# A change to a kernel

A Trainium2 kernel in raw Bass. Each change is traced through the code before it is run; then its result is given, and at the end why.

## The inputs

From the reference program:

~~~python
D_MODEL = 2048
BATCH = 1
SEQ = 256
DEPTH = 1
CHUNK = 64
Q_BLOCK = 128
N_BRANCH = 3
D_RNN = D_MODEL // 2
N_RNN_BLOCKS = 8
RNN_BLOCK = D_RNN // N_RNN_BLOCKS
CONV_WIDTH = 4
LRU_C = 8.0
N_HEADS = 8
HEAD_DIM = 128
D_ATTN = N_HEADS * HEAD_DIM
D_POOL = D_MODEL // 2
POOL_WINDOWS = (2, 4, 8, 16)
N_POOL_GROUPS = 4
POOL_GROUP = D_POOL // N_POOL_GROUPS
D_FF = ((-(-8 * D_MODEL // 3) + 255) // 256) * 256
NORM_EPS = 1e-6
IN_SIZES = (D_RNN, D_RNN, D_ATTN, D_ATTN, D_ATTN, N_HEADS, D_POOL, N_BRANCH * D_MODEL)
D_IN = D_RNN * 2 + D_ATTN * 3 + N_HEADS + D_POOL + N_BRANCH * D_MODEL
MIX_DIM = D_MODEL
RWKV_HEAD = 64
RWKV_DIM = MIX_DIM // 2
RWKV_HEADS = RWKV_DIM // RWKV_HEAD
RWKV_DECAY_LORA = max(32, int(round(1.8 * RWKV_DIM ** 0.5 / 32)) * 32)
RWKV_AAA_LORA = max(32, int(round(1.8 * RWKV_DIM ** 0.5 / 32)) * 32)
RWKV_MV_LORA = max(32, int(round(0.6 * RWKV_DIM ** 0.5 / 32)) * 32)
RWKV_GN_EPS = RWKV_HEAD * 1e-5
RWKV_L2_EPS = 1e-12
GDN_HEAD = 128
def setup_inputs(seed=0):
    out = dict(first_inputs(seed))
    for name, value in second_inputs(seed + 1).items():
        if name != "x":
            out[name + "_2"] = value
    return out
def setup_inputs(seed=0):
    import zlib
    import numpy as np
    out = dict(_drawn_inputs(seed))
    spreads = {}
    factors = {'b_rg': 37.67,
     'b_ig': 23.467,
     'rwkv_w_up_2': 8.0,
     'rwkv_a0_2': 3.591,
     'rwkv_k_k_2': 11.164,
     'rwkv_k_a_2': 2.701,
     'rwkv_r_k_2': 3.451,
     'rwkv_ln_w_2': 2.86,
     'rwkv_ln_b_2': 8.0,
     'gdn_norm_w_2': 3.067}
    for name, (base, spread) in spreads.items():
        noise = np.random.default_rng([zlib.crc32(name.encode()), seed]).standard_normal(out[name].shape)
        drawn = base * np.exp(spread * noise) if base else spread * noise
        out[name] = __import__('jax').numpy.asarray(drawn.astype(out[name].dtype))
    for name, factor in factors.items():
        out[name] = (out[name] * factor).astype(out[name].dtype)
    return out
~~~

## The kernel

This version passes the check below. Parts that the changes do not touch are left out, as marked.

~~~python
from contextlib import ExitStack
import concourse.bass as bass
from concourse import mybir
F32 = mybir.dt.float32
F32R = mybir.dt.float32r
ALU = mybir.AluOpType
ACT = mybir.ActivationFunctionType
AX_X = mybir.AxisListType.X
P = 128
T = 256
D = 2048
KT = D // P
NT = 8
H = 8
# ... lines 15 to 18 left out
KB = 1024
# ... lines 20 to 24 left out
        self.strips, self.bodies, self.sources = strips, bodies, sources
        ring, hi = self.ring, self.hi
        self.per = sum(n for n, _ in strips)
        self.base = before.base + before.per * before.bodies if before else 0
# ... lines 29 to 33 left out
        at = 0
# ... lines 35 to 47 left out
def build(nc, a, out):
    ctx = ExitStack()
    with ctx:
        base = -(-nc.sbuf_base // 64) * 64
        RING, XO, HHO, HLO, HO = base, base + 48 * KB, base + 64 * KB, base + 80 * KB, base + 96 * KB
        WO = base + 112 * KB
        CO = WO + 80 * KB
        used = {}
        def at(name, shape, off, dt=F32):
            return nc.alloc_sbuf_tensor_at(name, shape, dt, offset=off)
        const_at = [CO]
        def const(name, shape, dt=F32):
            n = 4
            for s in shape[1:]:
                n *= s
            t = at(name, shape, const_at[0], dt)
            const_at[0] += -(-n // 32) * 32
            assert const_at[0] <= nc.sbuf_usable_end, name
            return t
# ... lines 67 to 69 left out
        def bank(b):
            return psum[:, b, :]
# ... lines 72 to 82 left out
        U = {0: at("u_in", [P, KT, T], HO), 1: at("u_ffn", [P, KT, T], WO + 32 * KB)}
# ... lines 84 to 91 left out
        TO = WO + 48 * KB
# ... lines 93 to 101 left out
        gated_sum = at("gated_sum", [P, 2, CN], TO + 24 * KB)
        Fh = at("ffn_hi", [P, FT, T], HO, F32R)
        Fl = at("ffn_lo", [P, FT, T], HO + FT * KB, F32R)
# ... lines 105 to 113 stand in the diff
        ssq = const("sum_squares", [P, 2, 4])
        ssq2 = const("sum_squares_gained", [P, 2, 4])
        rcol, rcol1 = const("rstd_col", [P, 2]), const("rstd_col_final1", [P, 2])
        lam8 = const("lam8", [P, NT])
# ... lines 118 to 130 stand in the diff
        w_rg = at("w_rg_s", [P, NT, P], WO + 24 * KB)
# ... lines 132 to 138 stand in the diff
        groups = [[("g_mix", 16), ("conv_w", 32), ("conv_b", 8), ("b_rg", 8), ("b_ig", 8), ("lru_lambda", 8),
# ... lines 140 to 144 left out
        for g in groups:
            spans.append((ncols, sum(k for _, k in g)))
            for n, k in g:
                col[n] = ncols
# ... lines 149 to 157 stand in the diff
                                                     chunk_masks[:, 7, :], chunk_masks[:, 8, :])
# ... lines 159 to 164 stand in the diff
        CH = 64
# ... lines 166 to 182 left out
        kk, rw_tmp, bonus = slot("kk", HO), slot("rw_scratch", HO + 8 * KB), slot("bonus", HHO + 8 * KB)
# ... lines 184 to 196 left out
        y_rw = Vw
# ... lines 198 to 204 stand in the diff
        GU = (16, 64)
        x_gc, xt_gc = slot("gd_x_chunks", TO + 4 * KB, GU), slot("gd_xt_chunks", R2, GU)
# ... lines 207 to 212 left out
        o_g, o_sq = slot("gd_o", HO + 8 * KB), slot("gd_o_sq", TO)
# ... lines 214 to 219 left out
        def bc(m, n):
            return m[:].unsqueeze(1).to_broadcast([P, n, P])
# ... lines 222 to 235 stand in the diff
# ... lines 236 to 238 left out
        def step(name):
            e, k = step_of[name]
            made[e] += 1
            assert made[e] == k, name
            return step_sem[e]
        def at_step(name):
            e, k = step_of[name]
            return step_sem[e], k
        sems = {}
        def S(name):
            if name not in sems:
                sems[name] = sem(name)
            return sems[name]
# ... lines 252 to 254 left out
        par_landed = sem("params_landed")
# ... lines 256 to 263 left out
        ffn_silu, ffn_up, ffn_turned, rows_read, col_ready = (
# ... lines 265 to 267 left out
        mw_landed, mix_tables = sem("mixer_weights_landed"), sem("mixer_tables_built")
# ... lines 269 to 274 left out
        f_rows = sem("f_rows")
# ... lines 276 to 334 left out
            def settle(ins):
                n[0] += 1
                ins.then_inc(chain[name], 1)
                e.wait_ge(chain[name], n[0])
            return settle
        def loops(e, g, body, last=None):
# ... lines 341 to 349 left out
        def _(sp):
# ... lines 351 to 356 left out
            for g, tile in zip(groups, rows):
                r = 0
                for n, k in g:
# ... lines 360 to 365 left out
                    elif n == "rwkv_mu_2":
                        sp.dma_start(tile[r + 26:r + 27, 0:32], src[26 * P:3360].rearrange("(r c) -> r c", r=1)).then_inc(par_landed, 16)
                        sp.dma_start(tile[r:r + 26, :], src[0:26 * P].rearrange("(r c) -> r c", c=P)).then_inc(par_landed, 16)
# ... lines 369 to 372 left out
                    sp.dma_start(tile[r:r + k, :], src).then_inc(par_landed, 16)
# ... lines 374 to 380 stand in the diff
            def load(g, i, j0=0, j1=None):
                for j, src in list(enumerate(g.sources(i)))[j0:j1]:
                    wait(sp, chunks_used, g.chunk(i, j) - g.ring + 1)
                    sp.dma_start(raw[j % g.ring][:], src).then_inc(landed[j % g.ring], 16)
            def loads(g, last=None):
                loops(sp, g, lambda i: load(g, i), last)
            load(in1, 0, j0=4)
# ... lines 388 to 394 stand in the diff
# ... lines 395 to 398 left out
            sp.dma_start(gain_row[:], a["g_final"].unsqueeze(0).to_broadcast([P, D])).then_inc(gain_landed, 16)
# ... lines 400 to 439 left out
        def _(gp):
# ... lines 441 to 446 stand in the diff
                             pattern=[[-1, P]], channel_multiplier=1).then_inc(consts, 1)
            gp.affine_select(out=causal[:], in_=causal[:], compare_op=ALU.is_ge, fill=NEG, base=0,
                             pattern=[[-1, P]], channel_multiplier=1).then_inc(consts, 1)
# ... lines 450 to 452 left out
            for g, w in enumerate((2, 4, 8, 16)):
                for t in range(w - 1):
                    last = gp.memset(recip_cnt[:, g, t:t + 1], 1.0 / (t + 1))
            last.then_inc(mix_tables, 1)
# ... lines 457 to 473 stand in the diff
# ... lines 474 to 491 left out
            gp.wait_ge(chunks_used, dn1.end)
# ... lines 493 to 498 stand in the diff
            gp.wait_ge(S("rw_gram"), 20)
            gp.memset(state[:], 0.0).then_inc(S("rw_state"), 1)
            for half in range(2):
                hs = slice(4 * half, 4 * half + 4)
                for o, g, base, cm in ((0, x_g, -1, 1), (1, aqk, 0, -1)):
                    v = g[:].rearrange("p (c h) n -> p c h n", c=2)[:, :, hs, :]
                    gp.wait_ge(S("gd_gam"), 2 * half + o + 1)
                    gp.affine_select(out=v, in_=v, compare_op=ALU.is_ge, fill=0.0, base=base, pattern=[[0, 2], [0, 4], [-cm, P]],
                                     channel_multiplier=cm).then_inc(S("gd_gam_masked"), 1)
# ... lines 508 to 511 left out
        def _(pe):
# ... lines 513 to 520 left out
            tr(bank(0)[:, 0:KT], g_rows[:], ident[0:KT, 0:KT]).then_inc(g_turned, 1)
            def first_turn(q):
                pe.wait_ge(x_piece[q], 16)
                wait(pe, n_u, q - 1)
# ... lines 525 to 531 stand in the diff
# ... lines 532 to 677 left out
# ... lines 678 to 684 stand in the diff
# ... lines 685 to 730 left out
# ... lines 731 to 736 stand in the diff
                wait(pe, sc_exp, h - 1)
                s = bank(4 + h % 2)
                for t in range(2):
# ... lines 740 to 747 stand in the diff
# ... lines 748 to 808 left out
            def sums_of_heads(o, cols, src):
# ... lines 810 to 818 stand in the diff
                for n in range(n0, n1):
                    last = mm(bank(b0 + (n - n0) // 2)[:, (n % 2) * T:(n % 2 + 1) * T], m[:], src[:, n, :], start=(n % 2 == 0),
                              stop=True, skip_group_check=True)
                return last
            def token_scalars():
                pe.wait_ge(*at_step("g_out"))
                pe.wait_ge(*at_step("gd_cum"))
                pe.wait_ge(*at_step("gd_beta"))
                once = ident[0:2 * H, 0:2 * H].rearrange("p (h r) -> p h r", r=2)[:, :, 0]
                for c in range(2):
                    tk = slice(c * P, (c + 1) * P)
# ... lines 830 to 833 left out
            def in2_body(i):
                j = 0
                for s in range(2):
                    wait(pe, strips_out, in2.strip(i, s) - 1)
                    for c in range(4):
# ... lines 839 to 857 left out
                        if i == 3 and j == 0:
# ... lines 859 to 868 stand in the diff
                            head_sums(rw_tmp, 4, head_ones).then_inc(step("rk_sum"), 1)
# ... lines 870 to 881 stand in the diff
                tk = slice(cp * P, (cp + 1) * P)
# ... lines 883 to 939 left out
            for k in range(5):
# ... lines 941 to 947 left out
# ... lines 948 to 954 stand in the diff
                        tk = slice(c * P, (c + 1) * P)
# ... lines 956 to 1047 left out
            for k in range(5):
# ... lines 1049 to 1054 left out
                elif k == 2:
# ... lines 1056 to 1062 stand in the diff
                        tk = slice(c * P, (c + 1) * P)
# ... lines 1064 to 1071 left out
                    turn_v(0)
# ... lines 1073 to 1089 stand in the diff
                pe.wait_ge(S("gd_x_out"), 10 + b + 1)
# ... lines 1091 to 1127 left out
            def outputs():
                pe.wait_ge(S("gd_vn"), 1)
                for h in range(H):
# ... lines 1131 to 1134 left out
                    last = mm(b[:, o + P:o + T], v_new[:, h, :], aqk[:, 8 + h, :], start=False, stop=True, skip_group_check=True)
# ... lines 1136 to 1146 stand in the diff
# ... lines 1147 to 1149 left out
        def _(act):
# ... lines 1151 to 1387 left out
            A(gb[:], row_sums[:], ACT.Exp).then_inc(step("gd_eg_rows"), 1)
            act.wait_ge(*at_step("kk"))
            A(rw_tmp[:], kk[:], ACT.Square).then_inc(step("kk_sq"), 1)
# ... lines 1391 to 1395 left out
# ... lines 1396 to 1402 stand in the diff
            A(kk[:], cum[:], ACT.Exp).then_inc(step("e_plus"), 1)
# ... lines 1404 to 1410 left out
# ... lines 1411 to 1417 stand in the diff
# ... lines 1418 to 1420 left out
            for cp in range(2):
                for m, dst in enumerate((at_tok, bt_tok)):
                    act.wait_ge(S("rw_tok"), 4 * cp + m + 1)
                    A(dst[:, cp, :], psum[:, 2 * m:2 * m + 2, :].rearrange("p b n -> p (b n)"), ACT.Copy).then_inc(S("rw_ab_tok_out"), 1)
# ... lines 1425 to 1479 left out
            for m in range(4):
# ... lines 1481 to 1487 stand in the diff
# ... lines 1488 to 1491 left out
            act.wait_ge(S("gd_xt_made"), 1)
# ... lines 1493 to 1503 left out
            for b in range(4):
# ... lines 1505 to 1511 stand in the diff
# ... lines 1512 to 1526 left out
        def _(dve):
# ... lines 1528 to 1586 left out
            def softplus_series(tmp, w2, res):
                settle(V.tensor_scalar(res, w2, 1.0 / 17, None, ALU.mult))
                for m in range(15, 1, -2):
                    settle(V.scalar_tensor_tensor(res, res, 1.0 / m, w2, ALU.add, ALU.mult))
                settle(V.scalar_tensor_tensor(res, res, 1.0, tmp, ALU.add, ALU.mult))
# ... lines 1592 to 1597 left out
            def softplus_end(z, tmp, res):
                settle(V.tensor_scalar(tmp, z, 0.0, None, ALU.max))
                settle(V.scalar_tensor_tensor(res, res, 2.0, tmp, ALU.mult, ALU.add))
            def softplus(n, z, e, tmp, w2, res, meanwhile=None):
# ... lines 1602 to 1604 left out
# ... lines 1605 to 1610 stand in the diff
                    V.tensor_tensor(dst[:, bass.ds(i * 8 + s * 4, 4), :], pair(s % 2), rstds(), ALU.mult).then_inc(strips_out, 1)
# ... lines 1612 to 1634 left out
            def pool_level(w, src, dst, n0):
                V.tensor_tensor(dst[:, n0:, w:], src[:, n0:, w:], src[:, n0:, 0:T - w], ALU.add)
                settle(V.tensor_copy(dst[:, n0:, 0:w], src[:, n0:, 0:w]))
            pin = proj[:, 5 * NT:6 * NT, :]
# ... lines 1639 to 1652 stand in the diff
            chunks(in1, 0, 7, 8)
# ... lines 1654 to 1660 stand in the diff
# ... lines 1661 to 1730 left out
            V.tensor_tensor(t1b[:], t1b[:], ry, ALU.mult).then_inc(step("rnn_out"), 1)
# ... lines 1732 to 1740 stand in the diff
            V.tensor_tensor(yl[0][:], t1b[:], yh[0][:].bitcast(F32), ALU.subtract).then_inc(y_ready, 1)
# ... lines 1742 to 1752 stand in the diff
# ... lines 1753 to 1949 left out
            V.tensor_scalar(gn[0][:], row_sums[:], dtb[:], None, ALU.add).then_inc(step("ab_out"), 1)
            V.tensor_copy(lp[:, 0:2, :], bank(6).rearrange("p (k n) -> p k n", k=2))
            V.tensor_copy(lp[0:32, 2, :], bank(7)[0:32, 0:T]).then_inc(step("lora_out"), 1)
# ... lines 1953 to 1978 left out
            shifted(0).then_inc(step("r_shifted"), 1)
            chunks(in2, 2, 3, 4)
            dve.wait_ge(*at_step("gd_expA"))
            settle(V.tensor_scalar(gn[5][:], gn[4][:], alog[:], -1.0, ALU.mult, ALU.mult))
            for c in range(2):
                tk = slice(c * P, (c + 1) * P)
                last = V.tensor_tensor_scan(row_sums[:, tk], ones8[:, tk], gn[5][:, tk], 0.0, ALU.mult, ALU.add)
            settle(last)
            V.tensor_scalar(gn[7][:, 0:P], ones8[:, 0:P], row_sums[:, P - 1:P], None, ALU.mult)
            V.tensor_scalar(gn[5][:], row_sums[:], -1.0, None, ALU.mult).then_inc(step("gd_cum"), 1)
            dve.wait_ge(*at_step("ld_out"))
            settle(V.tensor_scalar(ld[:], ld[:], -0.6065306597126334, None, ALU.mult))
# ... lines 1991 to 1993 left out
            dve.wait_ge(*at_step("reset_built"))
# ... lines 1995 to 2001 left out
            V.tensor_tensor(ld[:], cum[:], ld[:], ALU.subtract).then_inc(step("l_prev"), 1)
# ... lines 2003 to 2008 left out
# ... lines 2009 to 2015 stand in the diff
            for n in range(NT):
                last = V.tensor_scalar(rw_tmp[:, n, :], a_lr[:, n, :], -1.0, pcol("rwkv_k_a_2", n), ALU.add, ALU.mult)
            settle(last)
# ... lines 2019 to 2025 stand in the diff
            for n in range(NT):
                last = V.scalar_tensor_tensor(rw_tmp[:, n, :], Rw[:, n, :], pcol("rwkv_r_k_2", n), Kw[:, n, :], ALU.mult, ALU.mult)
            last.then_inc(step("rk"), 1)
            chunks(in2, 3, 7, 8)
            dve.wait_ge(*at_step("kk_bc"))
            V.tensor_tensor(v4(kk[:]), psum[:, 4:8, :], v4(kk[:]), ALU.mult).then_inc(step("kk_out"), 1)
# ... lines 2032 to 2071 left out
            chunks(in2, 5, 5, 6)
# ... lines 2073 to 2082 stand in the diff
            dve.wait_ge(*at_step("gd_silu_v"))
            f(5, 0)
            f(5, 1)
            V.tensor_copy(Rt, kk[:]).then_inc(step("rw_fm"), 1)
            dve.wait_ge(*at_step("l2_bc"))
# ... lines 2088 to 2206 left out
# ... lines 2207 to 2217 stand in the diff
            normed(1)
# ... lines 2219 to 2221 left out
                last = V.tensor_tensor(q_g[:, h, :], cv[:, h // 2, P:T], bank(2 + h // 4)[:, (h % 4) * P:(h % 4 + 1) * P], ALU.mult)
# ... lines 2223 to 2229 stand in the diff
                V.tensor_copy(z_low[64:P, u, :].rearrange("p u n -> p (u n)"), bank(b)[64:P, :]).then_inc(S("gd_z_low_out"), 1)
# ... lines 2231 to 2248 left out
            V.tensor_tensor(v_new[:].rearrange("p k n -> p (k n)"), u_g[:, 8:16, :].rearrange("p k n -> p (k n)"),
                            psum[:, 2:4, :].rearrange("p b n -> p (b n)"), ALU.subtract).then_inc(S("gd_vn"), 1)
            chunks(wo2, 0, 1, 2)
            zz = proj2[:, 40:48, :]
            for b in range(4):
                dve.wait_ge(S("gd_o_sq"), b + 1)
                n = slice(2 * b, 2 * b + 2)
                last = V.scalar_tensor_tensor(o_g[:, n, :].rearrange("p k n -> p (k n)"), bank(b), pcol("gdn_norm_w_2"),
# ... lines 2257 to 2265 stand in the diff
                V.tensor_tensor(v4(yfin[:, 8 + 4 * q:12 + 4 * q, :]), v4(o_g[:, 4 * q:4 * q + 4, :]), psum[:, 6:8, :],
                                ALU.mult).then_inc(y2_made, 1)
            for q in range(2):
                dve.wait_ge(y2_hi, 2 + q)
                k = slice(8 + 4 * q, 12 + 4 * q)
                V.tensor_tensor(Ml[1][:, k, :], yfin[:, k, :], Mh[:, k, :].bitcast(F32), ALU.subtract).then_inc(y2_parts, 1)
# ... lines 2272 to 2314 left out
~~~

## The check

Each version is built for the chip and then run in the instruction-level simulator with its race detector on. The run must end, and the outputs must be finite and agree with the reference within bounds. A version can fail by a data race, a semaphore race, a deadlock, NaN or inf, wrong values, a read of memory that it has not written, or a refusal by the build. The simulator fills memory that was never written with NaN and refuses most reads of bytes that still belong to an earlier tile. The race detector takes semaphore waits and drains, with what follows from them, as order. Queue order serves between TensorE's matmuls and transposes, except in the row-tile case below; on another engine it does not order a compute instruction's write after an earlier compute instruction's read, whatever the distance. It also counts as data races, when nothing orders them, two engines on one PSUM bank and 32-partition quadrant, reads included; two matmuls from different row tiles of one tiling mode into one bank and quadrant; and two Pool instructions in which different Q7 cores both read or both write the same 16 partitions, the cores being counted from each operand's start partition. A wait on an engine's compute instruction covers its earlier compute instructions. Most reads of SBUF or PSUM bytes last written under another tensor's name are refused, padding included.

## Change 1, to the kernel above

~~~diff
--- before.py
+++ after.py
@@ -105,9 +105,11 @@
         act_gate = at("ffn_act", [P, 2, CN], HO + 2 * FT * KB)
         act_up = at("ffn_act_up", [P, 2, CN], HO + 2 * FT * KB + 4 * KB)
         ident = const("ident", [P, P])
+        pair_at = const_at[0]
         ones = const("ones", [P, P])
         causal_at = const_at[0]
-        causal = const("causal", [P, P])
+        causal, causal_r = const("causal", [P, P]), at("causal_r", [P, P], causal_at, F32R)
+        low_rows = const("low_rows", [64, 1])
         par1 = const("par1", [P, 316])
         rstd_at = const_at[0]
         rstd = const("rstd", [P, T])
@@ -118,13 +120,17 @@
         g_first = const("g_mix_col", [P, KT])
         g_rows = at("g_mix_rows", [KT, P], WO + 75 * KB)
         spt = [const(f"sp_tmp{n}", [P, NT]) for n in range(4)]
-        fT = [at(f"f_tmp{n}", [2 * H, T], TO + KB * n) for n in range(4)]
+        fT = [at(f"f_tmp{n}", [4 * H, T], TO + KB * n) for n in range(4)]
         ones_at = const_at[0]
         ones8 = const("ones_rows", [2 * H, T])
+        ones_twice = at("ones_rows_twice", [4 * H, T], ones_at)
+        row_sums_at = const_at[0]
         row_sums = const("row_sums", [2 * H, T])
-        bfor = const("b_forget_col", [2 * H, 1])
+        f_sums = at("forget_sums", [4 * H, T], row_sums_at)
+        bfor = const("b_forget_col", [4 * H, 1])
         wf_at = const_at[0]
         wf = const("w_forget", [P, KT, H])
+        ident_r = const("ident_r", [P, P], F32R)
         neg_max = const("neg_max", [P, 4])
         rowsum = const("rowsum", [P, 4])
         rows = [at(f"param_rows{n}", [P, P], WO + 76 * KB + 512 * n) for n in range(3)]
@@ -132,7 +138,7 @@
         w_ig = at("w_ig_s", [P, NT, P], WO + 28 * KB)
         w_pl = at("w_pool_s", [P, 4, 2, 256], WO + 32 * KB)
         recip_cnt = at("recip_cnt", [P, 4, T], WO + 16 * KB)
-        wf2 = at("w_forget_twice", [P, KT, 2 * H], TO)
+        wf2 = at("w_forget_rows", [P, KT, 4 * H], TO)
         probs = at("probs", [P, 2, 384], TO)
         probsT = at("probs_t", [P, 2, 384], TO + 3 * KB)
         vtok = at("v_tokens", [P, 2, 1024], HO + 8 * KB)
@@ -149,9 +155,11 @@
                 ncols += k
         def pcol(name, k=0, rows=P):
             return par1[0:rows, col[name] + k:col[name] + k + 1]
-        sel = const("head_rows", [2 * H, 8 * P])
-        hsel, hsel_pair = at("head_cols", [P, NT, 2 * H], wf_at), at("head_cols_pair", [P, NT, 2 * H], causal_at)
-        head_rstd = at("head_rstd", [2 * H, T], rstd_at)
+        sel_at = const_at[0]
+        sel = const("head_rows", [64, 8 * P])
+        sel_r = at("head_rows_r", [64, 8 * P], sel_at, F32R)
+        hsel, hsel_pair = at("head_cols", [P, NT, 4 * H], wf_at), at("head_cols_pair", [P, NT, 4 * H], pair_at)
+        head_rstd, head_rstd_r = at("head_rstd", [64, T], rstd_at), at("head_rstd_r", [64, T], ones_at, F32R)
         chunk_masks = const("chunk_masks", [P, 10, 64])
         chunk_masks_upper = at("chunk_masks_upper", [P, 10, 64], WO + 24 * KB)
         low_c, low0_t_c, upper_strict, upper_incl = ([chunk_masks[:, n, :] for n in range(6)], chunk_masks[:, 6, :],
@@ -159,6 +167,7 @@
         chunk_eye = chunk_masks[:, 9, :]
         head_ones = const("head_ones64", [P, P])
         chunk_decay = const("chunk_decay", [P, NT, 4])
+        f_rows_r = at("forget_rows_r", [4 * H, T], const_at[0], F32R)
         gb = const("gdn_b", [2 * H, T])
         alog, dtb = const("gdn_A_log_col", [2 * H, 1]), const("gdn_dt_col", [2 * H, 1])
         tokp = const("gdn_token_scalars", [P, 12, H])
@@ -198,7 +207,9 @@
         gn_sq = slot("gn_squares", WO)
         cv = proj2[:, 24:40, :]
         gn = [at(f"gdn_small{n}", [2 * H, T], HO + 8 * KB + KB * n) for n in range(8)]
-        kk_rows, l2_rows = at("kk_rows", [2 * H, T], ones_at), at("l2_rows", [2 * H, T], ones_at)
+        kk_rows, l2_rows = at("kk_rows", [64, T], ones_at), at("l2_rows", [64, T], ones_at)
+        kk_rows_r, l2_rows_r = at("kk_rows_r", [64, T], row_sums_at, F32R), at("l2_rows_r", [64, T], row_sums_at, F32R)
+        UP = slice(32, 64)
         l2s = slot("gdn_l2", TO + 16 * KB, (8, T))
         x_g, aqk = slot("gd_x", HLO, (16, P)), slot("gd_aqk_t", TO + 8 * KB, (16, P))
         nt_g, xt_g = slot("gd_nt", HO + 8 * KB, (16, P)), slot("gd_xt", TO + 16 * KB, (16, P))
@@ -222,14 +233,14 @@
         def bcc(m, n):
             return m.unsqueeze(1).to_broadcast([P, n, 64])
         STEPS = {
-            "gpsimd": ["rows_cleared", "masks_built", "reset_built"],
+            "gpsimd": ["rows_cleared", "masks_built", "pair_built", "reset_built"],
             "tensor": ["lora_mm", "lora_turned", "zw_mm", "za_mm", "g_mm", "gd_tok", "kk_sum", "kk_bc", "rk_sum", "gd_l2", "l2_bc",
                 "gd_g_rows0", "gd_g_rows1", "gd_gram", "gd_nt0", "gd_nt1", "gd_nt2", "gd_nt3", "gn_mean0", "gn_mean1", "gd_v_t0", "gd_v_t1", "gd_v_t2",
                 "gd_v_t3", "gn_var", "gd_k_t0", "gd_k_t1", "gn_bc0", "gn_bc1", "gd_eg", "gd_qk_gram", "gd_z_low0", "gd_z_low1", "gd_x_low0", "gd_x_low1", "gd_u0",
                 "gd_u1", "gd_u2", "gd_u3", "gd_w", "gd_s", "gd_ws", "gd_o0", "gd_o1", "gd_o2", "gd_o3", "gd_o_sum", "gd_o_bc0", "gd_o_bc1"],
             "scalar": ["lora_tok", "lora_act", "gd_beta", "gd_expA", "ld_out", "a_out", "g_out", "gd_eg_rows", "kk_sq", "gd_tok_exp",
                 "e_prev", "kk_root", "e_plus", "e_minus", "gd_sig_qk", "gd_sq", "gd_l2_root", "gd_sig_v", "gate_kept", "at_kept"],
-            "vector": ["wf_spread", "f_raw", "rnn_out", "x_rescaled", "lora_lo", "ab_out", "lora_out", "lora_in", "kk", "r_shifted", "gd_cum",
+            "vector": ["wf_spread", "f_raw", "rnn_out", "rows_rounded", "x_rescaled", "lora_lo", "ab_out", "lora_out", "lora_in", "kk", "r_shifted", "gd_cum",
                 "gd_tok_out", "l_prev", "gd_scalars", "kk_mean", "kk_rows", "rk", "kk_out", "at_made", "rw_bonus", "gd_cv_qk", "rt_made",
                 "gd_silu_qk", "bt_made", "gd_cv_v", "gd_l2_mean", "l2_rows", "kw_made", "gd_silu_v", "rw_fm", "gd_qk"],
         }
@@ -374,7 +385,8 @@
                     r += k
             with nc.allow_non_contiguous_dma(reason="8 values"):
                 for r in range(2):
-                    sp.dma_start(bfor[r:2 * H:2, :], a["b_forget"].rearrange("a h -> h a")).then_inc(par_landed, 16)
+                    for r0 in (0, 2 * H):
+                        sp.dma_start(bfor[r0 + r:r0 + 2 * H:2, :], a["b_forget"].rearrange("a h -> h a")).then_inc(par_landed, 16)
                     sp.dma_start(alog[r:2 * H:2, :], a["gdn_A_log_2"].rearrange("a h -> h a")).then_inc(par_landed, 16)
                     sp.dma_start(dtb[r:2 * H:2, :], a["gdn_dt_bias_2"].rearrange("a h -> h a")).then_inc(par_landed, 16)
                 sp.dma_start(wf[:], w_in[:, :, 5120:5128]).then_inc(par_landed, 16)
@@ -388,7 +400,11 @@
             sp.dma_start(w_rg[:], a["w_rg"][0].rearrange("n c d -> c n d")).then_inc(mw_landed, 16)
             sp.dma_start(w_ig[:], a["w_ig"][0].rearrange("n c d -> c n d")).then_inc(mw_landed, 16)
             sp.dma_start(w_pl[:], a["w_pool"][0].rearrange("g (t p) d -> p g t d", p=P)).then_inc(mw_landed, 16)
-            for i in range(1, in1.bodies):
+            load(in1, 1)
+            sp.wait_ge(mix_tables, 2)
+            for r in range(2 * H, 64, 2 * H):
+                sp.dma_start(sel[r:r + 2 * H, :], sel[0:2 * H, :]).then_inc(S("head_rows_copied"), 16)
+            for i in range(2, in1.bodies):
                 load(in1, i)
             for i in range(mer.bodies):
                 load(mer, i)
@@ -441,6 +457,7 @@
             settle = settler(gp, "gpsimd")
             gp.memset(rows[1][:], 0.0).then_inc(step("rows_cleared"), 1)
             gp.memset(ident[:], 0.0)
+            gp.memset(low_rows[:], 0.0)
             gp.memset(causal[:], 0.0)
             settle(gp.memset(ones[:], 1.0))
             gp.affine_select(out=ident[:], in_=ident[:], compare_op=ALU.not_equal, fill=1.0, base=0,
@@ -457,17 +474,23 @@
             def keep(m, base, pattern, cm):
                 settle(gp.affine_select(out=m[:], in_=m[:], compare_op=ALU.is_ge, fill=0.0, base=base,
                                         pattern=pattern, channel_multiplier=cm))
-            settle(gp.memset(sel[:], 1.0))
-            keep(sel, 0, [[1, 8 * P]], -64)
-            gp.affine_select(out=sel[:], in_=sel[:], compare_op=ALU.is_ge, fill=0.0, base=63, pattern=[[-1, 8 * P]],
+            settle(gp.affine_select(out=low_rows[:], in_=low_rows[:], compare_op=ALU.is_ge, fill=-1.0, base=47, pattern=[[0, 1]],
+                                    channel_multiplier=-1))
+            gp.affine_select(out=low_rows[0:32, :], in_=low_rows[0:32, :], compare_op=ALU.is_ge, fill=-1.0, base=15, pattern=[[0, 1]],
+                             channel_multiplier=-1)
+            sel_rows = sel[0:2 * H, :]
+            settle(gp.memset(sel_rows, 1.0))
+            keep(sel_rows, 0, [[1, 8 * P]], -64)
+            gp.affine_select(out=sel_rows, in_=sel_rows, compare_op=ALU.is_ge, fill=0.0, base=63, pattern=[[-1, 8 * P]],
                              channel_multiplier=64).then_inc(mix_tables, 1)
             gp.wait_ge(ffn_split, FF // CN)
-            for m in (head_ones, hsel, hsel_pair):
+            for m in (head_ones, hsel):
                 settle(gp.memset(m[:], 1.0))
-            keep(hsel, 0, [[P, NT], [-64, 2 * H]], 1)
-            keep(hsel, 63, [[-P, NT], [64, 2 * H]], -1)
-            keep(hsel_pair, 0, [[-2, NT], [1, 2 * H]], 0)
-            keep(hsel_pair, 1, [[2, NT], [-1, 2 * H]], 0)
+            twice = lambda m: m[:].rearrange("p n (m r) -> p n m r", m=2)
+            settle(gp.affine_select(out=twice(hsel), in_=twice(hsel), compare_op=ALU.is_ge, fill=0.0, base=0,
+                                    pattern=[[P, NT], [0, 2], [-64, 2 * H]], channel_multiplier=1))
+            settle(gp.affine_select(out=twice(hsel), in_=twice(hsel), compare_op=ALU.is_ge, fill=0.0, base=63,
+                                    pattern=[[-P, NT], [0, 2], [64, 2 * H]], channel_multiplier=-1))
             keep(head_ones, 0, [[-CH, P // CH], [0, CH]], 1)
             keep(head_ones, CH - 1, [[CH, P // CH], [0, CH]], -1)
             def chunk_mask(m, first):
@@ -493,6 +516,12 @@
             settle(gp.memset(chunk_masks_upper[:], 1.0))
             chunk_mask(chunk_masks_upper, CH)
             gp.tensor_tensor(chunk_masks[:], chunk_masks[:], chunk_masks_upper[:], ALU.add).then_inc(step("masks_built"), 1)
+            gp.wait_ge(rows_read, 2)
+            settle(gp.memset(hsel_pair[:], 1.0))
+            settle(gp.affine_select(out=twice(hsel_pair), in_=twice(hsel_pair), compare_op=ALU.is_ge, fill=0.0, base=0,
+                                    pattern=[[-2, NT], [0, 2], [1, 2 * H]], channel_multiplier=0))
+            gp.affine_select(out=twice(hsel_pair), in_=twice(hsel_pair), compare_op=ALU.is_ge, fill=0.0, base=1,
+                             pattern=[[2, NT], [0, 2], [-1, 2 * H]], channel_multiplier=0).then_inc(step("pair_built"), 1)
             gp.wait_ge(*at_step("r_shifted"))
             settle(gp.memset(reset, 1.0))
             gp.memset(reset.rearrange("p k (c t) -> p (k c) t", t=CH)[:, :, 0:1], 0.0).then_inc(step("reset_built"), 1)
@@ -525,7 +554,7 @@
                 turn_x(q, 2 + q % 2, X)
             def turn_params():
                 pe.wait_ge(n_u, 4)
-                pe.wait_ge(par_landed, 16 * (sum(len(g) for g in groups) + 8))
+                pe.wait_ge(par_landed, 16 * (sum(len(g) for g in groups) + 10))
                 for (c, k), tile in zip(spans, rows):
                     last = tr(bank(6)[:, c:c + k], tile[0:k, :], ident[0:k, 0:k])
                 last.then_inc(par_turned, 1)
@@ -678,7 +707,7 @@
             def forget_logits():
                 pe.wait_ge(*at_step("wf_spread"))
                 for k in range(KT):
-                    last = mm(bank(5)[0:2 * H, 0:T], wf2[:, k, :], U[0][:, k, :], start=(k == 0), stop=(k == KT - 1))
+                    last = mm(bank(5)[0:4 * H, 0:T], wf2[:, k, :], U[0][:, k, :], start=(k == 0), stop=(k == KT - 1))
                 last.then_inc(f_logits, 1)
             def pool_products():
                 pe.wait_ge(*at_step("f_raw"))
@@ -731,6 +760,7 @@
             q, kk = proj[:, 2 * NT:3 * NT, :], proj[:, 3 * NT:4 * NT, :]
             def scores(h):
                 if h == 0:
+                    pe.wait_ge(*at_step("rows_rounded"))
                     pe.wait_ge(f_rows, 1)
                     pe.wait_ge(mix_tables, 2)
                     pe.wait_ge(i_sig, NT)
@@ -740,8 +770,8 @@
                     n, o = (t + 1) * P, t * P
                     dst = s[:, t * P:t * P + n]
                     mm(dst, q[:, h, o:o + P], kk[:, h, 0:n], start=(t == 0), stop=False, skip_group_check=True)
-                    mm(dst, sel[:, h * P:(h + 1) * P], row_sums[:, 0:n], start=False, stop=False, skip_group_check=True)
-                    last = mm(s[:, t * P + o:t * P + n], ident[:], causal[:], start=False, stop=True, skip_group_check=True)
+                    mm(dst, sel_r[0:4 * H, h * P:(h + 1) * P], f_rows_r[:, 0:n], start=False, stop=False, skip_group_check=True)
+                    last = mm(s[:, t * P + o:t * P + n], ident_r[:], causal_r[:], start=False, stop=True, skip_group_check=True)
                 last.then_inc(sc_mm, 1)
             def turn(h):
                 pe.wait_ge(sc_p, h + 1)
@@ -810,9 +840,9 @@
                 for n in range(NT):
                     last = mm(o, cols[:, n, :], src[:, n, :], start=(n == 0), stop=(n == NT - 1), skip_group_check=True)
                 return last
-            def over_heads(b0, rows, n0=0, n1=NT):
+            def over_heads(b0, rows, n0=0, n1=NT, heads=sel_r[UP, :]):
                 for n in range(n0, n1):
-                    last = mm(bank(b0 + (n - n0) // 2)[:, (n % 2) * T:(n % 2 + 1) * T], sel[:, n * P:(n + 1) * P], rows[:],
+                    last = mm(bank(b0 + (n - n0) // 2)[:, (n % 2) * T:(n % 2 + 1) * T], heads[:, n * P:(n + 1) * P], rows,
                               start=(n % 2 == 0), stop=True, skip_group_check=True)
                 return last
             def head_sums(src, b0, m, n0=0, n1=NT):
@@ -859,10 +889,10 @@
                             pe.wait_ge(*at_step("masks_built"))
                             pe.wait_ge(*at_step("gd_tok_out"))
                             pe.wait_ge(*at_step("kk_sq"))
-                            sums_of_heads(bank(6)[0:2 * H, 0:T], hsel, rw_tmp).then_inc(step("kk_sum"), 1)
+                            sums_of_heads(bank(6)[UP, 0:T], hsel, rw_tmp).then_inc(step("kk_sum"), 1)
                         if i == 3 and j == 5:
                             pe.wait_ge(*at_step("kk_rows"))
-                            over_heads(4, kk_rows).then_inc(step("kk_bc"), 1)
+                            over_heads(4, kk_rows_r[UP, :]).then_inc(step("kk_bc"), 1)
                         if i == 4 and j == 0:
                             pe.wait_ge(*at_step("rk"))
                             pe.wait_ge(*at_step("kk_out"))
@@ -870,12 +900,13 @@
                         if i == 5 and j == 4:
                             pe.wait_ge(*at_step("rw_bonus"))
                             pe.wait_ge(*at_step("gd_sq"))
-                            sums_of_heads(bank(4)[0:2 * H, 0:T], hsel_pair, l2s).then_inc(step("gd_l2"), 1)
+                            pe.wait_ge(*at_step("pair_built"))
+                            sums_of_heads(bank(4)[UP, 0:T], hsel_pair, l2s).then_inc(step("gd_l2"), 1)
                         j += 1
             for i in range(in2.bodies):
                 in2_body(i)
             pe.wait_ge(*at_step("l2_rows"))
-            over_heads(4, l2_rows).then_inc(step("l2_bc"), 1)
+            over_heads(4, l2_rows_r[UP, :]).then_inc(step("l2_bc"), 1)
             pe.wait_ge(strips_out, in2.sbase + in2.ns * in2.bodies)
             pe.wait_ge(*at_step("kw_made"))
             for cp in range(2):
@@ -948,7 +979,7 @@
                 inverse_x(k, 3)
                 if k < 2:
                     pe.wait_ge(S("gd_fall"), 2 * k)
-                    over_heads(2, row_sums, 4 * k, 4 * k + 4).then_inc(step(f"gd_g_rows{k}"), 1)
+                    over_heads(2, row_sums[:], 4 * k, 4 * k + 4, sel_r[0:2 * H, :].bitcast(F32)).then_inc(step(f"gd_g_rows{k}"), 1)
                 elif k == 2:
                     pe.wait_ge(S("gd_fall"), 4)
                     for c in range(2):
@@ -1056,7 +1087,7 @@
                     turn_k(1)
                 elif k == 3:
                     pe.wait_ge(S("gn_m"), 1)
-                    over_heads(2, head_rstd, 4, 8).then_inc(step("gn_bc1"), 1)
+                    over_heads(2, head_rstd_r[UP, :], 4, 8).then_inc(step("gn_bc1"), 1)
                 else:
                     pe.wait_ge(S("gd_qg"), 1)
                     for c in range(2):
@@ -1073,17 +1104,17 @@
                 elif k == 1:
                     pe.wait_ge(S("gn_sq"), 2)
                     pe.wait_ge(S("gd_v_beta"), 4)
-                    sums_of_heads(bank(2)[0:2 * H, 0:T], hsel, gn_sq).then_inc(step("gn_var"), 1)
+                    sums_of_heads(bank(2)[UP, 0:T], hsel, gn_sq).then_inc(step("gn_var"), 1)
                     turn_k(0)
                 elif k == 2:
                     pe.wait_ge(S("gd_k_out"), 2)
                     pe.wait_ge(S("gn_rows"), 1)
-                    over_heads(2, head_rstd, 0, 4).then_inc(step("gn_bc0"), 1)
+                    over_heads(2, head_rstd_r[UP, :], 0, 4).then_inc(step("gn_bc0"), 1)
                 elif k == 3:
                     pe.wait_ge(S("gn_m"), 2)
                     pe.wait_ge(*at_step("gd_eg_rows"))
                     for h in range(H):
-                        last = mm(bank(2 + h // 4)[:, (h % 4) * P:(h % 4 + 1) * P], sel[:, h * P:(h + 1) * P], gb[:, P:T],
+                        last = mm(bank(2 + h // 4)[:, (h % 4) * P:(h % 4 + 1) * P], sel_r[0:2 * H, h * P:(h + 1) * P].bitcast(F32), gb[:, P:T],
                                   start=(h % 4 == 0), stop=True, skip_group_check=True)
                     last.then_inc(step("gd_eg"), 1)
             for b in range(2):
@@ -1136,11 +1167,11 @@
                     if h % 2:
                         last.then_inc(step(f"gd_o{h // 2}"), 1)
                 pe.wait_ge(S("gd_o_sq"), 4)
-                sums_of_heads(bank(6)[0:2 * H, 0:T], hsel_pair, o_sq).then_inc(step("gd_o_sum"), 1)
+                sums_of_heads(bank(6)[UP, 0:T], hsel_pair, o_sq).then_inc(step("gd_o_sum"), 1)
                 pe.wait_ge(S("gd_o_rows"), 1)
-                over_heads(6, head_rstd, 0, 4).then_inc(step("gd_o_bc0"), 1)
+                over_heads(6, head_rstd_r[UP, :], 0, 4).then_inc(step("gd_o_bc0"), 1)
                 pe.wait_ge(y2_made, 1)
-                over_heads(6, head_rstd, 4, 8).then_inc(step("gd_o_bc1"), 1)
+                over_heads(6, head_rstd_r[UP, :], 4, 8).then_inc(step("gd_o_bc1"), 1)
             values()
             last_turn = out_product(wo2, y2_parts, 0, 3, (None, state_product, outputs))
             ups(up2, 1, 3, last_turn)
@@ -1396,7 +1427,7 @@
             A(ld[:], ld[:], ACT.Exp).then_inc(step("e_prev"), 1)
             chunks(in2, 3, 1, 4)
             act.wait_ge(*at_step("kk_mean"))
-            A(kk_rows[:], kk_rows[:], ACT.Sqrt).then_inc(step("kk_root"), 1)
+            A(kk_rows[UP, :], kk_rows[UP, :], ACT.Sqrt).then_inc(step("kk_root"), 1)
             chunks(in2, 3, 4, 8)
             chunks(in2, 4, 0, 4)
             act.wait_ge(*at_step("at_made"))
@@ -1411,7 +1442,7 @@
             A(l2s[:], cv[:, 0:8, :], ACT.Square).then_inc(step("gd_sq"), 1)
             chunks(in2, 5, 4, 7)
             act.wait_ge(*at_step("gd_l2_mean"))
-            A(l2_rows[:], l2_rows[:], ACT.Sqrt).then_inc(step("gd_l2_root"), 1)
+            A(l2_rows[UP, :], l2_rows[UP, :], ACT.Sqrt).then_inc(step("gd_l2_root"), 1)
             chunks(in2, 5, 7, 8)
             act.wait_ge(*at_step("gd_cv_v"))
             A(cv[:, 8:16, :], spare, ACT.Sigmoid).then_inc(step("gd_sig_v"), 1)
@@ -1481,7 +1512,7 @@
                 scaled_v(m)
             scaled_k(0)
             act.wait_ge(S("gn_mean_sq"), 1)
-            A(head_rstd[:], head_rstd[:], ACT.Sqrt).then_inc(S("gn_root"), 1)
+            A(head_rstd[UP, :], head_rstd[UP, :], ACT.Sqrt).then_inc(S("gn_root"), 1)
             scaled_k(1)
             chunk_hi(0)
             chunk_hi(1)
@@ -1505,7 +1536,7 @@
                 act.wait_ge(*at_step(f"gd_o{b}"))
                 A(o_sq[:, 2 * b:2 * b + 2, :].rearrange("p k n -> p (k n)"), bank(b), ACT.Square).then_inc(S("gd_o_sq"), 1)
             act.wait_ge(S("gd_o_mean"), 1)
-            A(head_rstd[:], head_rstd[:], ACT.Sqrt).then_inc(S("gd_o_root"), 1)
+            A(head_rstd[UP, :], head_rstd[UP, :], ACT.Sqrt).then_inc(S("gd_o_root"), 1)
             for q in range(2):
                 act.wait_ge(y2_made, q + 1)
                 A(Mh[:, 8 + 4 * q:12 + 4 * q, :], yfin[:, 8 + 4 * q:12 + 4 * q, :], ACT.Copy).then_inc(y2_hi, 1)
@@ -1605,6 +1636,12 @@
                 softplus_argument(n, e, tmp, w2)
                 softplus_series(tmp, w2, res)
                 softplus_end(z, tmp, res)
+            def split_rows(rows, r, p):
+                settle(V.tensor_copy(r[p, :], rows[p, :]))
+                return V.scalar_tensor_tensor(r[p, :], r[p, :].bitcast(F32), low_rows[p, :], rows[p, :], ALU.mult, ALU.add)
+            def inverse_rows(rows, r):
+                settle(V.reciprocal(rows[UP, :], rows[UP, :]))
+                return split_rows(rows, r, UP)
             def to_proj(g, dst):
                 def f(i, s):
                     strip_done(dve, g, i, s)
@@ -1639,14 +1676,16 @@
             flat = lambda t: t.rearrange("p k n -> p (k n)")
             chunks(in1, 0, 4, 5)
             to_slot(0, 0)
-            dve.wait_ge(par_landed, 16 * (sum(len(g) for g in groups) + 8))
-            V.tensor_copy(wf2[:].rearrange("p k (m r) -> p (k m) r", r=2),
-                          wf[:].rearrange("p k m -> p (k m)").unsqueeze(2).to_broadcast([P, KT * H, 2])).then_inc(step("wf_spread"), 1)
+            dve.wait_ge(par_landed, 16 * (sum(len(g) for g in groups) + 10))
+            for m in range(2):
+                last = V.tensor_copy(wf2[:, :, 2 * H * m:2 * H * (m + 1)].rearrange("p k (h r) -> p k h r", r=2),
+                                     wf[:].unsqueeze(3).to_broadcast([P, KT, H, 2]))
+            last.then_inc(step("wf_spread"), 1)
             chunks(in1, 0, 5, 6)
             c0 = col["lru_lambda"]
             settle(V.tensor_scalar(spt[0][:], par1[:, c0:c0 + NT], -1.0, None, ALU.mult))
             V.scalar_tensor_tensor(spt[1][:], spt[0][:], -1.0, spt[0][:], ALU.mult, ALU.max).then_inc(sp_abs, 1)
-            V.memset(ones8[:], 1.0)
+            V.memset(ones_twice[:], 1.0)
             chunks(in1, 0, 6, 7)
             softplus_argument(0, spt[1][:], spt[2][:], spt[3][:])
             softplus_series(spt[2][:], spt[3][:], lam8[:])
@@ -1654,7 +1693,7 @@
             softplus_end(spt[0][:], spt[2][:], lam8[:])
             V.tensor_scalar(lam8[:], lam8[:], -8.0, None, ALU.mult).then_inc(lam_ready, 1)
             dve.wait_ge(f_logits, 1)
-            V.tensor_tensor(row_sums[:], bank(5)[0:2 * H, 0:T], rstd[0:2 * H, :], ALU.mult).then_inc(step("f_raw"), 1)
+            V.tensor_tensor(f_sums[:], bank(5)[0:4 * H, 0:T], rstd[0:4 * H, :], ALU.mult).then_inc(step("f_raw"), 1)
             chunks(in1, 1, 0, 1)
             to_slot(0, 1)
             chunks(in1, 1, 1, 2)
@@ -1732,9 +1771,13 @@
             chunks(in1, 4, 7, 8)
             chunks(in1, 5, 0, 1)
             to_slot(4, 1)
+            dve.wait_ge(S("head_rows_copied"), 48)
+            V.tensor_copy(ident_r[:], ident[:])
+            V.tensor_copy(causal_r[:], causal[:])
+            V.tensor_copy(sel_r[:], sel[:]).then_inc(step("rows_rounded"), 1)
             chunks(in1, 5, 1, 2)
             dve.wait_ge(*at_step("f_raw"))
-            settle(V.tensor_scalar(fT[0][:], row_sums[:], bfor[:], -1.0, ALU.add, ALU.mult))
+            settle(V.tensor_scalar(fT[0][:], f_sums[:], bfor[:], -1.0, ALU.add, ALU.mult))
             V.scalar_tensor_tensor(fT[1][:], fT[0][:], -1.0, fT[0][:], ALU.mult, ALU.max).then_inc(sp_abs, 1)
             chunks(in1, 5, 2, 3)
             dve.wait_ge(y_hi, 2)
@@ -1742,11 +1785,12 @@
             chunks(in1, 5, 3, 4)
             softplus_argument(1, fT[1][:], fT[2][:], fT[3][:])
             chunks(in1, 5, 4, 5)
-            softplus_series(fT[2][:], fT[3][:], row_sums[:])
+            softplus_series(fT[2][:], fT[3][:], f_sums[:])
             chunks(in1, 5, 5, 6)
-            softplus_end(fT[0][:], fT[2][:], row_sums[:])
-            settle(V.tensor_tensor_scan(fT[0][:], ones8[:], row_sums[:], 0.0, ALU.mult, ALU.subtract))
-            V.tensor_scalar(row_sums[:], fT[0][:], -1.0, None, ALU.mult).then_inc(f_rows, 1)
+            softplus_end(fT[0][:], fT[2][:], f_sums[:])
+            settle(V.tensor_tensor_scan(fT[0][:], ones_twice[:], f_sums[:], 0.0, ALU.mult, ALU.subtract))
+            settle(V.tensor_scalar(f_sums[:], fT[0][:], -1.0, None, ALU.mult))
+            split_rows(f_sums, f_rows_r, slice(0, 4 * H)).then_inc(f_rows, 1)
             chunks(in1, 5, 6, 8)
             def row_max(h):
                 dve.wait_ge(sc_mm, h + 1)
@@ -2009,7 +2053,7 @@
             shift_difference(2)
             chunks(in2, 3, 2, 3)
             dve.wait_ge(*at_step("kk_sum"))
-            V.tensor_scalar(kk_rows[:], bank(6)[0:2 * H, 0:T], 1e-12, None, ALU.add).then_inc(step("kk_mean"), 1)
+            V.tensor_scalar(kk_rows[UP, :], bank(6)[UP, 0:T], 1e-12, None, ALU.add).then_inc(step("kk_mean"), 1)
             settle(shifted(2))
             chunks(in2, 3, 3, 4)
             dve.wait_ge(*at_step("a_out"))
@@ -2019,7 +2063,7 @@
             chunks(in2, 3, 4, 5)
             f(3, 0)
             dve.wait_ge(*at_step("kk_root"))
-            V.reciprocal(kk_rows[:], kk_rows[:]).then_inc(step("kk_rows"), 1)
+            inverse_rows(kk_rows, kk_rows_r).then_inc(step("kk_rows"), 1)
             chunks(in2, 3, 5, 6)
             settle(V.scalar_tensor_tensor(Kw, rw_tmp[:], 1.0, Kw, ALU.add, ALU.mult))
             chunks(in2, 3, 6, 7)
@@ -2073,10 +2117,10 @@
             conv(1, 3).then_inc(step("gd_cv_v"), 1)
             chunks(in2, 5, 6, 7)
             dve.wait_ge(*at_step("gd_l2"))
-            V.tensor_scalar(l2_rows[:], bank(4)[0:2 * H, 0:T], 1e-6, None, ALU.add).then_inc(step("gd_l2_mean"), 1)
+            V.tensor_scalar(l2_rows[UP, :], bank(4)[UP, 0:T], 1e-6, None, ALU.add).then_inc(step("gd_l2_mean"), 1)
             chunks(in2, 5, 7, 8)
             dve.wait_ge(*at_step("gd_l2_root"))
-            V.reciprocal(l2_rows[:], l2_rows[:]).then_inc(step("l2_rows"), 1)
+            inverse_rows(l2_rows, l2_rows_r).then_inc(step("l2_rows"), 1)
             V.tensor_tensor(Kw, Kw, cum[:], ALU.mult).then_inc(step("kw_made"), 1)
             dve.wait_ge(*at_step("gd_sig_v"))
             V.tensor_tensor(cv[:, 8:16, :], cv[:, 8:16, :], spare, ALU.mult).then_inc(step("gd_silu_v"), 1)
@@ -2207,11 +2251,11 @@
             chunk_z(1)
             chunk_x(1)
             dve.wait_ge(*at_step("gn_var"))
-            V.tensor_scalar(head_rstd[:], bank(2)[0:2 * H, 0:T], 1.0 / 64, 64e-5, ALU.mult, ALU.add).then_inc(S("gn_mean_sq"), 1)
+            V.tensor_scalar(head_rstd[UP, :], bank(2)[UP, 0:T], 1.0 / 64, 64e-5, ALU.mult, ALU.add).then_inc(S("gn_mean_sq"), 1)
             chunk_z(2)
             chunk_x(2)
             dve.wait_ge(S("gn_root"), 1)
-            V.reciprocal(head_rstd[:], head_rstd[:]).then_inc(S("gn_rows"), 1)
+            inverse_rows(head_rstd, head_rstd_r).then_inc(S("gn_rows"), 1)
             normed(0)
             chunk_z(3)
             chunk_x(3)
@@ -2223,7 +2267,7 @@
             last.then_inc(S("gd_qg"), 1)
             chunk_x(4)
             dve.wait_ge(S("gd_x_out"), 12)
-            V.memset(head_rstd[:, 0:1], 0.0).then_inc(S("gd_xt_made"), 1)
+            V.memset(head_rstd[UP, 0:1], 0.0).then_inc(S("gd_xt_made"), 1)
             for b in range(2):
                 u = slice(8 * b, 8 * b + 8)
                 dve.wait_ge(*at_step(f"gd_z_low{b}"))
@@ -2257,9 +2301,9 @@
                                               zz[:, n, :].rearrange("p k n -> p (k n)"), ALU.mult, ALU.mult)
             last.then_inc(S("gd_oz"), 1)
             dve.wait_ge(*at_step("gd_o_sum"))
-            V.tensor_scalar(head_rstd[:], bank(6)[0:2 * H, 0:T], 1.0 / P, 1e-6, ALU.mult, ALU.add).then_inc(S("gd_o_mean"), 1)
+            V.tensor_scalar(head_rstd[UP, :], bank(6)[UP, 0:T], 1.0 / P, 1e-6, ALU.mult, ALU.add).then_inc(S("gd_o_mean"), 1)
             dve.wait_ge(S("gd_o_root"), 1)
-            V.reciprocal(head_rstd[:], head_rstd[:]).then_inc(S("gd_o_rows"), 1)
+            inverse_rows(head_rstd, head_rstd_r).then_inc(S("gd_o_rows"), 1)
             dve.wait_ge(S("gd_oz"), 1)
             for q in range(2):
                 dve.wait_ge(*at_step(f"gd_o_bc{q}"))
~~~

### Trace

1. The diff, hunk by hunk.
- Allocations: `low_rows` [64,1], `ident_r`; F32R aliases `causal_r`, `sel_r`, `f_rows_r` (over `gb`); `fT`, `bfor`, `wf2`, `hsel`, `hsel_pair` widened to 32; `ones_twice`, `f_sums` alias `ones8`, `row_sums`; `sel` to 64 partitions; `hsel_pair` moved to `pair_at`; `head_rstd_r` at `ones_at`; `kk_rows_r`, `l2_rows_r` at `row_sums_at`; `UP` = 32:64.
- `STEPS`: adds `pair_built`, `rows_rounded`.
- SP: two more `bfor` DMAs; three `sel` to `sel` copies on `head_rows_copied` after `mix_tables` 2.
- GpSimd: `low_rows` memset and two selects; `sel_rows`; doubled `hsel`; `hsel_pair` built later, after `rows_read` 2.
- PE: `par_landed` +10; bank 5 logits on 32 partitions; `scores` uses F32R operands; `sums_of_heads` writes partitions `UP` of banks 6, 4, 2, 6; `over_heads` reads partitions 32:64.
- ACT: four `Sqrt` on `UP`.
- DVE: `split_rows`, `inverse_rows`, rounding copies, `f_sums` chain, `UP` slices.

2. Counts. `par_landed`: the `for r in range(2)` loop had 3 DMAs a trip, now 4, so two more; +8 becomes +10 on both PE and DVE. `bfor`: (r, r0) = (0,0) rows 0,2..14; (0,16) rows 16..30; (1,0) rows 1..15; (1,16) rows 17..31. All 32 rows are written. `head_rows_copied`: r = 16, 32, 48, three DMAs, 48 in total, and the wait is for the full 48. Step order: `pair_built` is issued between `masks_built` and `reset_built`; `rows_rounded` after `rnn_out` and before `x_rescaled`. Both match the lists.

3. Space. The growth per partition: `low_rows` 32 B, `ident_r` 512 B. `sel` stays 4096 B a row. `hsel_pair` needs 8·32·4 = 1024 B at `pair_at`: `ones` 512 + `causal` 512, ending just before `low_rows`. `hsel` needs 1024 B at `wf_at`: `wf` 16·8·4 = 512 + `ident_r` 512, ending before `neg_max`. `wf2` is 16·32·4 = 2 KiB at `TO`. Nothing spills into an unplanned neighbour.

4. Does `hsel` overwrite `ident_r` while scores read it? Its memset follows `gp.wait_ge(ffn_split, FF // CN)`, a first-layer FFN event later than attention. Does `hsel_pair` clobber a live `ones`? It follows `gp.wait_ge(rows_read, 2)`; the readers of `ones` and the incrementers of `rows_read` are left out.

5. Deadlock around SP. `sp.wait_ge(mix_tables, 2)` stands after `load(in1, 1)`. GpSimd's two printed `mix_tables` increments follow only memsets and selects with `settle`; no printed wait there depends on a later SP load. DVE waits for `head_rows_copied` in body 5, after SP issued the copies before body 2. No cycle appears in the printed lines.

6. `low_rows`, values. After the memset to 0, the first select keeps where 47 − p ≥ 0, so rows 48..63 become −1. The second, on rows 0:32, keeps where 15 − p ≥ 0, so rows 16..31 become −1. In `split_rows` rows with 0 give 0·r + x = x rounded (high part); rows with −1 give x − r (low part). The matmul against the repeated `sel` rows sums high and low.

7. `low_rows`, order. The memset is covered by `settle(gp.memset(ones[:], 1.0))`. The first select is settled, so the second follows it. The second has no increment, but the later select on `sel_rows` increments `mix_tables` to 2, and a wait on it covers earlier GpSimd instructions. Chain: SP waits `mix_tables` 2, issues the copies, DVE waits `head_rows_copied` 48, and only then reaches `split_rows(f_sums, ...)`. Closed by that wait. All operands start at partition 0, so core k meets the same 16 partitions in neighbouring Pool instructions.

8. `sel` copies. Three DMAs read rows 0:16 and write 16:32, 32:48, 48:64, disjoint. `V.tensor_copy(sel_r[:], sel[:])` runs in place after the wait for 48. Afterwards the bytes carry the name `head_rows_r`; every printed reader is changed to `sel_r` (`scores`, the default `heads`, `gd_g_rows`, `gd_eg`). `causal_r` likewise is read by `scores` after `rows_rounded`, whose increment covers the two copies before it.

9. Names on the forget path. `f_sums` is written by `f_raw` on 32 rows from bank 5 rows 0:32, which `forget_logits` writes; `rstd[0:32]` is part of a [P,T] tile. `wf2` columns 0:16 and 16:32 are both written, m = 0 and 1. In `split_rows` the copy is settled, and the read `r[p, :].bitcast(F32)` is under the writer's name. PE reads `f_rows_r` after `f_rows` 1. `row_sums` and `gb` reuse those bytes in the second layer; the printed scan writes `row_sums[:, tk]` before its reads.

10. `ones8`. The diff changes `V.memset(ones8[:], 1.0)` to `V.memset(ones_twice[:], 1.0)`. `ones8` is `const("ones_rows", ...)`; `ones_twice` is `at("ones_rows_twice", [4 * H, T], ones_at)`, another tensor on the same bytes. The first-layer scan is moved to `ones_twice[:]` and is sound. The second-layer lines are untouched: `V.tensor_tensor_scan(row_sums[:, tk], ones8[:, tk], gn[5][:, tk], ...)` and `V.tensor_scalar(gn[7][:, 0:P], ones8[:, 0:P], ...)`. For c = 0 the scan reads `ones_rows` partitions 0..15, columns 0:128, bytes last written as `ones_rows_twice`. Is there a rewrite under `ones8` in between? None is printed; in the passing version the first-layer memset was the printed writer, and `kk_rows` (on `ones_at`) is written only later, at `kk_mean`. The check refuses most reads of bytes last written under another name. On the printed lines this read fails on every schedule.

11. `UP` path. `sums_of_heads` takes `hsel[:, n, :]` of 128×32 and writes PSUM partitions 32:64; the Trainium skill, TensorE: Matmul & The Clock Gate, states that the output's start partition sets the column tile and may be 0, 32, 64 or 96. In `over_heads` both `sel_r[UP, ...]` and the rows start at partition 32, K = 32. In `split_rows` both SBUF inputs and the pointer scalar use the same slice `p`, so their start partitions agree, as the Trainium skill, VectorE: DVE Perf Modes, says the compiler back end requires.

12. Row tiles. `over_heads` now uses row tile 32. In `outputs` bank 6 is written by `sums_of_heads`, then by `over_heads(6, ...)` after `gd_o_rows`, which follows `gd_o_sum`. `kk_bc` on banks 4..7 follows `kk_rows`, which follows `kk_sum` on bank 6. These are semaphore ordered. F32R operands with K = 32 inside the `scores` group: on their legality the Trainium skill does not say.

13. Aliases at `UP`. `kk_rows_r` and `l2_rows_r` use partitions 32:64 at `row_sums_at`, disjoint from `row_sums` on 0:16. `l2_rows_r` is written after `gd_l2`, later on PE than `kk_bc`. `head_rstd_r` at `ones_at` follows `gn_var`, later than `l2_bc`; its second write follows `gd_o_sum`, later than `gn_bc1`.

14. Weighing. Counts, space and the new orders close on printed lines. The fault that follows from printed lines is step 10: the second-layer scan reads `ones8`, whose bytes were last written as `ones_twice`. A build refusal of the F32R forms or a race in left-out code is possible but unsupported. The forecast is a refused read of bytes that belong to another tensor.

Verdict before the run: it reads memory that it has not written, or goes out of bounds (chance of passing: 14 in 100).

### Result

The version read memory that it had not written, or went out of bounds.

~~~text
RuntimeError: Attempt to read data for sbuf tensor ones_rows_116 (id: 73) accessed memory that's potentially conflicting with
  - ones_rows_twice_117 (line 57, 
~~~

## Trying a fix

Step 10 found it. `ones_rows_116` (id 73) is `ones8`, the tensor being read; `ones_rows_twice_117` is `ones_twice`, the conflicting writer. The 57 of the cut message belongs to `ones_twice`'s allocation through `at`. One allocation under both Python names also serves any left-out reader of `ones8`.

~~~diff
--- before.py
+++ after.py
@@ -123,6 +123,6 @@
         fT = [at(f"f_tmp{n}", [4 * H, T], TO + KB * n) for n in range(4)]
         ones_at = const_at[0]
-        ones8 = const("ones_rows", [2 * H, T])
-        ones_twice = at("ones_rows_twice", [4 * H, T], ones_at)
+        ones_twice = const("ones_rows_twice", [4 * H, T])
+        ones8 = ones_twice[0:2 * H, :]
         row_sums_at = const_at[0]
         row_sums = const("row_sums", [2 * H, T])
~~~

The second-layer scan and `gn[7]` then read rows 0:16 under the name that the memset wrote, and `kk_mean` overwrites only rows 32:64, later. The constant still takes 1024 bytes a partition, so no offset moves. `ones8` becomes a view, which the printed slices accept. What remains is a fault that the refused read hid, perhaps `row_sums` against `f_sums`, or a race in left-out code; the fix itself is likely sound. Chance of passing: 77 in 100.

The patched version passed the check.

The run confirms the repair for the build and the simulator; it was not run on a chip. It only quiets the name check: the same engine writes 1.0 to the same 32 partitions and the same rows are read, with no added order. Nothing of the change is given up but the second allocation. No left-out reader of `ones8` is shown, so that benefit is untested. No other printed place needs the same mend.

## Why change 1 failed

The deciding rule comes from the check's description, not from a skill page: most reads of bytes last written under another tensor's name are refused. Before the change, `V.memset(ones8[:], 1.0)` wrote the bytes under the name that the second-layer reads use, and so protected them. By the code only the checker objects; a chip would read the same ones (not run).

The trace in hindsight. Step 10 decided it, with the right cause. It leaned on left-out lines holding no rewrite under `ones8`; the message bears that out for the refused read. Steps 4 and 9 rested partly on left-out lines: the readers of `ones`, the increments of `rows_read`, and other users of the `row_sums` and `gb` bytes. The failing run got past the build, and the patched version passes with those lines as they were, which settles these doubts and step 12's doubt on F32R operands with K = 32 for the build and the simulator, not for the chip. Step 9 says that the printed scan writes `row_sums` before its reads, but the printed `ab_out` line reads `row_sums[:]` before that scan; the pass shows that a left-out line writes those bytes under that name first. Steps 11 and 12 put `over_heads` on partitions 32:64 without exception, but the `gd_g_rows` call passes `row_sums[:]` with `sel_r[0:2 * H, :]`, which start at partition 0. No second fault showed.

To carry over. When a change adds an alias over an existing SBUF tensor and moves the write to the alias, list every remaining read under the old name, in distant unchanged code too, and confirm that the last write of the read bytes before it is under that name.
